# Kernel tail of a gated-sigmoid kernel: closing barrier, semaphore cleanup and the wait for the final store, rewritten after compilation

A Trainium2 kernel in Tile, reviewed for correctness before it was run.

## The reference

~~~python
import numpy as np
def setup_inputs():
    return {
        "x": np.random.randn(8192, 8192).astype(np.float32),
    }
def reference(x: np.ndarray) -> np.ndarray:
    a, b = np.split(x, 2, axis=-1)
    return a * (1 / (1 + np.exp(-b)))
import numpy as _np_drawn
_drawn = setup_inputs
def setup_inputs():
    _np_drawn.random.seed(32211537)
    return _drawn()
~~~

## The kernel before

This version passed the check below.

~~~python
from contextlib import ExitStack
import concourse.bass as bass
import concourse.tile as tile
from concourse import mybir
from concourse._compat import with_exitstack
def _tiles(ctx, tc, x, out):
    nc = tc.nc
    P = nc.NUM_PARTITIONS
    DEP = mybir.DependencyInfo(mybir.DependencyClass.Sync, mybir.DependencyReason.DATA)
    fp32 = mybir.dt.float32
    SIG = mybir.ActivationFunctionType.Sigmoid
    n_rows, n_cols = x.shape
    half = n_cols // 2
    R = 2
    SLOTS = 2
    n_tiles = n_rows // (P * R)
    x_t = x.rearrange("(n p r) m -> n p (r m)", p=P, r=R)
    out_t = out.rearrange("(n p r) m -> n p (r m)", p=P, r=R)
    pool = ctx.enter_context(tc.tile_pool(name="io", bufs=1))
    xs = [pool.tile([P, R * n_cols], fp32, name=f"x_sb{k}") for k in range(SLOTS)]
    os = [pool.tile([P, R * half], fp32, name=f"o_sb{k}") for k in range(SLOTS)]
    def implied(later, *earlier):
        for e in earlier:
            tc.declare_no_dep(later.ins, e.ins, reason="follows from the waits that are kept")
    gone = [{k: [] for k in ("loads", "sigs", "muls", "stores")} for _ in range(SLOTS)]
    last_stores = [[] for _ in range(SLOTS)]
    for i in range(n_tiles):
        old = gone[i % SLOTS]
        freed = last_stores[i % SLOTS]
        now = {k: [] for k in old}
        rows = xs[i % SLOTS].rearrange("p (r h m) -> p r h m", r=R, h=2)
        packed = os[i % SLOTS].rearrange("p (r m) -> p r m", r=R)
        load = nc.sync.dma_start(out=xs[i % SLOTS], in_=x_t[i])
        implied(load, *old["loads"], *old["sigs"])
        now["loads"].append(load)
        if 0 < i < n_tiles - 1:
            parts = [(slice(0, R), slice(0, half))]
        else:
            w = half // 2
            parts = [
                (slice(r, r + 1), slice(c * w, (c + 1) * w)) for r in range(R) for c in range(2)
            ]
        def store(cols):
            ins = nc.scalar.dma_start(out=out_t[i, :, cols], in_=os[i % SLOTS][:, cols])
            now["stores"].append(ins)
        chunks = []
        for k, (r, c) in enumerate(parts):
            b = rows[:, r, 1, c]
            sig = nc.scalar.activation(out=b, in_=b, func=SIG)
            mul = nc.vector.tensor_mul(out=packed[:, r, c], in0=rows[:, r, 0, c], in1=b)
            implied(sig, *old["sigs"], *old["muls"], *old["loads"])
            implied(mul, *old["muls"], *old["loads"], *now["loads"])
            by_sigmoid = i % 2 == 1 and len(parts) == 1
            implied(mul, *(s for s in old["stores"] if by_sigmoid or s not in freed))
            if by_sigmoid:
                for s in freed:
                    tc.add_manual_dep(sig.ins, s.ins.name, DEP, reason="frees the output slot")
            tc.keep_in_program_order(sig)
            now["sigs"].append(sig)
            now["muls"].append(mul)
            chunks.append(slice(r.start * half + c.start, r.start * half + c.stop))
            if i == n_tiles - 1 and k > 0:
                store(chunks[k - 1])
        store(chunks[-1] if i == n_tiles - 1 else slice(0, R * half))
        for s in now["stores"]:
            implied(s, *old["loads"], *old["sigs"], *old["muls"], *now["loads"], *now["sigs"])
        for k in old:
            old[k] += now[k]
        last_stores[i % SLOTS] = now["stores"]
def _launch_early(nc):
    SP = mybir.EngineType.SP
    entry, body = (b.instructions for b in nc.main_func.blocks[:2])
    load = next(i for i in body if i.engine == SP and i.opcode == "DMACopy")
    assert not load.sync_info.on_wait
    body.remove(load)
    where = next(k for k, i in enumerate(entry) if i.engine == SP and i.opcode == "Drain")
    entry.insert(where, load)
def _one_closing_barrier(nc):
    SP, POOL = mybir.EngineType.SP, mybir.EngineType.Pool
    ACT = mybir.EngineType.Activation
    block = nc.main_func.blocks[2].instructions
    waits = block[0]
    assert waits.engine == SP and waits.opcode == "Drain" and len(waits.sync_info.on_wait) > 1
    pool = [i for i in block if i.engine == POOL]
    drain1, gather1, release1, reset, clear, drain2, gather2, release2 = pool
    assert reset.is_reset_sema and clear.opcode == "ISA"
    others = [i for i in block[1:] if i.engine != POOL]
    arrive_and_leave = others[: len(others) // 2]
    body = nc.main_func.blocks[1].instructions
    last = [i for i in body if i.engine == ACT and i.opcode == "DMACopy"][-1].sync_info.on_update[0].id
    landings = sorted(waits.sync_info.on_wait, key=lambda w: w.id == last)
    pool_waits = [
        mybir.InstEventSemaphore(
            name=nc.get_next_instruction_name(),
            engine=POOL,
            debug=waits.debug,
            sync_info=mybir.SyncInfo(on_wait=[w], on_update=[]),
        )
        for w in landings
    ]
    block[:] = arrive_and_leave + [drain1, gather1, *pool_waits, reset, clear, drain2, release1]
@with_exitstack
def kernel_body(
    ctx: ExitStack,
    tc: tile.TileContext,
    x: bass.AP,
    out: bass.AP,
):
    nc = tc.nc
    with ExitStack() as pools:
        _tiles(pools, tc, x, out)
    tc.close()
    tc.compile()
    _launch_early(nc)
    _one_closing_barrier(nc)
_INS = ['x']
_OUTS = [((8192, 4096), 'float32')]
def kernel(**inputs):
    import numpy as _np
    import concourse.bacc as _bacc
    import concourse.tile as _tile
    from concourse import mybir as _mybir
    from concourse.bass_utils import run_bass_kernel_spmd as _run
    nc = _bacc.Bacc("TRN2", target_bir_lowering=False, num_devices=1)
    arrays, args = {}, []
    for name in _INS:
        a = _np.ascontiguousarray(inputs[name])
        if a.dtype.kind in "iu":
            a = a.astype(_np.int64)
        arrays[f"in_{name}_dram"] = a
        args.append(nc.dram_tensor(f"in_{name}_dram", a.shape, _mybir.dt.from_np(a.dtype), kind="ExternalInput").ap())
    for i, (shape, dtype) in enumerate(_OUTS):
        dt = _mybir.dt.from_np(_np.dtype(dtype))
        args.append(nc.dram_tensor(f"out_{i}_dram", shape, dt, kind="ExternalOutput").ap())
    with _tile.TileContext(nc) as tc:
        kernel_body(tc, *args)
    r = _run(nc, [arrays], core_ids=[0])
    got = tuple(r.results[0][f"out_{i}_dram"] for i in range(len(_OUTS)))
    return got[0]
~~~

## The change

The change shortens the end of the kernel. The other engines now only arrive at the closing barrier and stop. Pool waits for every DMA lane except the one that carries the final store, and clears all the semaphores but that lane's. SP alone waits for the final store and takes that lane's count back to zero with a subtraction in the same instruction, so Pool's cleanup overlaps the last transfer.

~~~diff
--- before.py
+++ after.py
@@ -74,9 +74,9 @@
     assert not load.sync_info.on_wait
     body.remove(load)
     where = next(k for k, i in enumerate(entry) if i.engine == SP and i.opcode == "Drain")
     entry.insert(where, load)
-def _one_closing_barrier(nc):
+def _close_on_sync(nc):
     SP, POOL = mybir.EngineType.SP, mybir.EngineType.Pool
     ACT = mybir.EngineType.Activation
     block = nc.main_func.blocks[2].instructions
     waits = block[0]
@@ -84,22 +84,45 @@
     pool = [i for i in block if i.engine == POOL]
     drain1, gather1, release1, reset, clear, drain2, gather2, release2 = pool
     assert reset.is_reset_sema and clear.opcode == "ISA"
     others = [i for i in block[1:] if i.engine != POOL]
-    arrive_and_leave = others[: len(others) // 2]
+    arrive = [i for i in others[: len(others) // 2] if i.opcode == "Drain"]
+    assert len(arrive) == 4
     body = nc.main_func.blocks[1].instructions
     last = [i for i in body if i.engine == ACT and i.opcode == "DMACopy"][-1].sync_info.on_update[0].id
-    landings = sorted(waits.sync_info.on_wait, key=lambda w: w.id == last)
-    pool_waits = [
-        mybir.InstEventSemaphore(
+    final = [w for w in waits.sync_info.on_wait if w.id == last]
+    assert len(final) == 1
+    def event(engine, wait, update=()):
+        return mybir.InstEventSemaphore(
             name=nc.get_next_instruction_name(),
-            engine=POOL,
+            engine=engine,
             debug=waits.debug,
-            sync_info=mybir.SyncInfo(on_wait=[w], on_update=[]),
+            sync_info=mybir.SyncInfo(on_wait=[wait], on_update=list(update)),
         )
-        for w in landings
+    n = len(block)
+    for lo, hi in ((reset.reset_range_start, last), (last + 1, reset.reset_range_stop)):
+        if lo < hi:
+            nc.gpsimd.sem_clear(range(lo, hi))
+    clears = block[n:]
+    assert clears and all(i.opcode == "ISA" for i in clears)
+    back = mybir.SyncUpdate(
+        sync_type="semaphore",
+        id=last,
+        ant_name=final[0].ant_name,
+        update_mode="sem-sub-imm",
+        update_value=final[0].wait_value,
+        update_reg=None,
+    )
+    block[:] = [
+        *arrive,
+        drain1,
+        gather1,
+        *(event(POOL, w) for w in waits.sync_info.on_wait if w.id != last),
+        reset,
+        *clears,
+        drain2,
+        event(SP, final[0], [back]),
     ]
-    block[:] = arrive_and_leave + [drain1, gather1, *pool_waits, reset, clear, drain2, release1]
 @with_exitstack
 def kernel_body(
     ctx: ExitStack,
     tc: tile.TileContext,
@@ -111,9 +134,9 @@
         _tiles(pools, tc, x, out)
     tc.close()
     tc.compile()
     _launch_early(nc)
-    _one_closing_barrier(nc)
+    _close_on_sync(nc)
 _INS = ['x']
 _OUTS = [((8192, 4096), 'float32')]
 def kernel(**inputs):
     import numpy as _np
~~~

## The check

The check is the build for the chip, then a run in the instruction-level simulator with its race detector on. The run must end, and the outputs must be finite and agree with the reference within bounds. The ways it can end:

A. it passes
B. a data race: two accesses to the same memory (SBUF, PSUM or DRAM) that nothing orders, a PSUM bank conflict among them
C. a semaphore race: a wait that different increments can meet, or an increment or clear that is not ordered with a wait and can change what the wait sees
D. deadlock or hang: instructions wait on each other for ever, whether the build finds the cycle, the simulator stops, or the run times out
E. NaN or inf turns up in an output or on the way
F. wrong values: finite, but they differ from the reference by more than the check allows
G. a read of memory that was never written or still holds another tile's data, or an access out of bounds
H. the build refuses the kernel: no space, an operand or instruction that the hardware rules do not allow, or a check of the builder such as low-precision accumulation
I. the chip stops the program with an error

## The review, before the run

The data path in `_tiles` and the early load are untouched. With 8192 rows and `P * R` = 256 there are 32 tiles, giving 32 loads on SP and 31 + 4 = 35 stores on ACT. SBUF slots, shapes, numerics and the declared non-dependencies are as in the version that passed. Only block 2 of the function is new.

**Barrier counts.** `arrive` keeps four Drains from the first barrier, and an assertion checks the number. `gather1` therefore gets the same four arrivals as before. `release1` and all four leaving waits are dropped together, so no engine waits for a release and no release count is left over. `gather2` and `release2` were already absent.

**Pool's clears.** Clearing a compute semaphore needs its engine to be finished. The arrivals and `gather1` order that. Clearing a DMA lane needs its increments landed. Pool still waits on each entry with `w.id != last`. A lane missing from that list would be one SP had already observed, and SP's arrival covers it. The two clear ranges, `(start, last)` and `(last + 1, stop)`, leave out exactly the live lane; an empty side is skipped.

**The lane of the final store.** SP executes `event(SP, final[0], [back])`. The wait value is the lane's full tick, so it can be met only when every increment on the lane has landed. The Trainium skill page "DMA: Bandwidth & Descriptors" says only the full count proves that the data has arrived. If 67 transfers spread evenly over eight lanes, this is about 8 × 16 = 128 or 9 × 16 = 144. Subtracting `final[0].wait_value` then leaves zero.

**Earlier waits on the same lane.** SP no longer waits for `gather1`, so the subtraction must follow other engines' waits by some other path.
- ACT's waits precede its last `DMACopy` in queue order.
- DVE's waits precede the last multiply, for which the stores at the end of ACT's queue wait.
- SP's own waits precede by program order.
- Pool skips this lane, and PE has no work in the kernel body.

The path from DVE through ACT's store to the lane count and then SP is complete. No wait can meet the subtraction early.

**End of run.** SP cannot finish before the final store lands, so the output is complete. Pool's chain depends on nothing from SP after its arrival, so there is no cycle.

**Build.** `nc.gpsimd.sem_clear` is called after `tc.compile()`. It must append to block 2 and be encoded without a further pass. `clears and all(i.opcode == "ISA" ...)` catches an append elsewhere or a different opcode. The original clear was the same kind of ISA instruction in the same block. The subtraction uses the same number as the wait, which suits an instruction with one immediate.

**Least trust: `reset`.** It stays whole, with `reset_range_start` to `reset_range_stop` including `last`, and it now runs while the final store may be in flight.
- If it wrote semaphores, the lane would fall to zero, SP would wait for about 128 and see at most 16, and the run would hang.
- If the detector counted it as a clear, it would be unordered with SP's wait.

Against that, the builder emits a separate `clear` over the same range right after it, which would be redundant if `reset` zeroed the counts. The more likely reading is a Pool-side drain that drops software-DMA bookkeeping. This kernel issues every DMA from `nc.sync` and `nc.scalar`, and the skill page "DMA: Bandwidth & Descriptors" puts both on the hardware descriptor path. That makes `reset` probably harmless here, though no line of the kernel proves it.

Chances: A 62%, B 2%, C 18%, D 6%, E 0.5%, F 1%, G 1%, H 8.5%, I 1%.

Forecast: A.

## The result

The version passed the check. It also gave the right result on a Trainium2 chip.

## Which parts matter

Each of these was run through the same check:

- the change without its part at lines 88 to 101 (from `arrive_and_leave = others[: len(others) // 2]`) of the kernel before: passed the check

## Why

**What the runs decide.** The changed version passed the check and gave the right result on a chip. The other run put back lines 88 to 101 of the earlier kernel, which is the whole old tail, leaving in effect only the new function name. Its pass shows that the old tail still works. It does not separate the new tail's parts, so what follows rests on the code.

**The live lane against Pool's clears.** While Pool cleans up, the final store may still be raising its lane. The ranges `((reset.reset_range_start, last), (last + 1, reset.reset_range_stop))` leave out exactly that number, and the old `clear` is not kept in `block[:]`. A second range starting at `last` would have put a clear of that lane beside SP's wait with nothing ordering the two. Had the clear come first, the count would have restarted from zero and SP's wait could not have been met (not run).

**The other lanes.** Pool waits for every entry with `w.id != last` before `reset` and `*clears`, so increments on those lanes land before the clears. Compute semaphores are covered by the four `arrive` Drains and `gather1`. Dropping these waits would have let a clear meet a late increment (not run).

**SP's wait and subtraction.** `event(SP, final[0], [back])` waits for the lane's closing value and subtracts the same number, `final[0].wait_value`. By the Trainium skill page "DMA: Bandwidth & Descriptors", only the full count means that the data has landed. The lane then stands at zero. Subtracting only 16 would have left a remainder for the next run to start from (not run).

**Earlier waits on that lane.** The subtraction must come after every other wait on the lane.
- `last` is read from the last ACT `DMACopy` in the built block, so ACT's waits stand before it in ACT's queue.
- The final trip's stores read what the multiplies wrote, and the `implied` call on stores does not name `now["muls"]`. Each store therefore still waits for its multiply, which places the Vector engine's waits ahead of the full count.
- SP's own waits precede the event in program order.

**The barrier.** `arrive` keeps only Drains. The leaving waits and `release1` go together. In the old block the leaving waits stand before `release1`, on the other engines. If they wait for `release1`, as the names suggest, keeping them with it removed would have left those engines waiting for ever (not run).

**The late clears.** `nc.gpsimd.sem_clear` runs after `tc.compile()`. The assertion `clears and all(i.opcode == "ISA" for i in clears)` held, so the instructions were appended to the expected block with the expected opcode. The build accepted them.

**What stays open.** `reset` still names the full range, which the split ranges take to include `last`, and may run while the final store is in flight. If it zeroed counts before the closing value was reached, SP's wait could not have been met. The run ended and the detector was silent, so `reset` evidently did not do that here. Whether it writes no semaphores at all, or simply took effect late, is not shown. Nor do the lines printed show what each barrier instruction adds and subtracts.

## On a chip

The chip gave the right result, so the tail works there at least once. How many executions followed one another is not shown, so a count left on a semaphore for the next run is closed only by the code's arithmetic in `back` and `clears`, and for the barrier's own counts no printed line settles it. That the full count proves the final store has landed rests on the skill page "DMA: Bandwidth & Descriptors".

## The review in hindsight

The forecast was right. The deciding step was the walk through "Earlier waits on the same lane", which traced DVE through ACT's store to the lane count and then to SP. With the excluded number in the clear ranges, it closed the semaphore-race suspicion by code, apart from `reset`.

Two steps had no printed line behind them. "A lane missing from that list would be one SP had already observed" agrees with Tile, which emits a wait only when the needed tick is ahead of what the engine has observed, but the printed code does not show how that list is formed. The treatment of `reset` inferred harmlessness from the separate `clear` that follows it. The review said that no line proves this, and the runs agree with its conclusion without saying why. Leaving 18% on C for that point was fair.

## What to carry to other kernels

When a kernel's closing barrier is rewritten by hand, list every semaphore that is cleared or subtracted from and, for each, what orders that step after its last increment and its last wait on any engine. A lane still in flight must stay out of every clear, and its one remaining waiter should wait for the full count before taking it down. When a release is removed, check that every wait on it is removed too. A DMA's data is known to have landed only at the full count; where several transfers in flight share a lane, that is the count of all of them.
